# A change to a kernel

A Trainium2 kernel in raw Bass for eight cores. Each change is traced through the code before it is run; then its result is given, and at the end why.

## The inputs

From the reference program:

~~~python
D_MODEL = 1024
BATCH = 8
SEQ = 8192
DEPTH = 2
DEC_BATCH = 32
DEC_SEQ = 64
PAST_LEN = 4096
CHUNK = 64
MLP_CHUNK = 128
HEAD_DIM = 64
D_A = 512
N_HEADS_A = D_A // HEAD_DIM
D_B = 256
POOL_WINDOWS = (2, 4, 8, 16)
N_POOL_GROUPS = len(POOL_WINDOWS)
POOL_GROUP_DIM = D_B // N_POOL_GROUPS
POOL_STATE = max(POOL_WINDOWS) - 1
D_C = 256
N_HEADS_C = D_C // HEAD_DIM
CONV_W = 3
D_MIX = D_A + D_B + D_C
D_IN = 2 * D_A + D_B + 3 * D_C
D_FF = -(-8 * D_MODEL // (3 * 256)) * 256
ALPHA = (2 * DEPTH) ** 0.25
BETA = (8 * DEPTH) ** -0.25
LN_EPS = 1e-5
kernel_name = 'hybrid_stream_gmlp_pool_shortconv_step'
def setup_inputs(seed: int = 0) -> dict:
    key = jax.random.key(seed)
    ks = jax.random.split(key, 24)
    f32 = jnp.float32
    nrm = lambda k, shp, sc: jax.random.normal(k, shp, f32) * sc
    return {
        'x_prompt': nrm(ks[0], (BATCH, SEQ, D_MODEL), 1.0),
        'x_sample': nrm(ks[1], (DEC_BATCH, DEC_SEQ, D_MODEL), 1.0),
        'state_pool': nrm(ks[2], (DEPTH, DEC_BATCH, POOL_STATE, D_B), 1.0),
        'state_conv': nrm(ks[3], (DEPTH, DEC_BATCH, CONV_W - 1, D_C), 1.0),
        'ln_mix_g': 1.0 + nrm(ks[4], (DEPTH, D_MODEL), 0.02),
        'ln_mix_b': nrm(ks[5], (DEPTH, D_MODEL), 0.02),
        'w_in': nrm(ks[6], (DEPTH, D_MODEL, D_IN), D_MODEL ** -0.5),
        'v_norm_g': 1.0 + nrm(ks[7], (DEPTH, D_A), 0.02),
        'v_norm_b': nrm(ks[8], (DEPTH, D_A), 0.02),
        'w_spatial': nrm(ks[9], (DEPTH, N_HEADS_A, MLP_CHUNK, MLP_CHUNK), MLP_CHUNK ** -0.5),
        'b_spatial': 1.0 + nrm(ks[10], (DEPTH, N_HEADS_A, MLP_CHUNK), 0.02),
        'w_pool': nrm(ks[11], (DEPTH, N_POOL_GROUPS, POOL_GROUP_DIM, POOL_GROUP_DIM), POOL_GROUP_DIM ** -0.5),
        'pool_scale': 1.0 + nrm(ks[12], (DEPTH, D_B), 0.1),
        'conv_w': nrm(ks[13], (DEPTH, CONV_W, D_C), CONV_W ** -0.5),
        'w_out': nrm(ks[14], (DEPTH, D_MIX, D_MODEL), BETA * D_MIX ** -0.5),
        'ln_ffn_g': 1.0 + nrm(ks[15], (DEPTH, D_MODEL), 0.02),
        'ln_ffn_b': nrm(ks[16], (DEPTH, D_MODEL), 0.02),
        'w_gate': nrm(ks[17], (DEPTH, D_MODEL, D_FF), D_MODEL ** -0.5),
        'w_up': nrm(ks[18], (DEPTH, D_MODEL, D_FF), D_MODEL ** -0.5),
        'w_down': nrm(ks[19], (DEPTH, D_FF, D_MODEL), BETA * D_FF ** -0.5),
    }
~~~

## The kernel

This version passes the check below. Parts that the changes do not touch are left out, as marked.

~~~python
import contextlib
import math
import numpy as np
import concourse.bass as bass
import concourse.mybir as mybir
from concourse.bass_utils import run_bass_kernel_spmd
F32 = mybir.dt.float32
BF16 = mybir.dt.bfloat16
AF = mybir.ActivationFunctionType
ALU = mybir.AluOpType
D = 1024
DFF = 2816
NFC = 22
ALPHA = float(4 ** 0.25)
# ... lines 15 to 22 stand in the diff
        self.eng = eng
        self.fn = fn
        self.deps = []
# ... lines 26 to 29 left out
class Sched:
# ... lines 31 to 37 left out
    def add(self, eng, fn, reads=(), writes=(), dma_chan=None):
# ... lines 39 to 47 left out
        for k in reads:
            st = res.get(k)
            if st is None:
                st = res[k] = [{}, {}]
            for o in st[0].values():
                dep(o, True)
        for k in writes:
            st = res.get(k)
            if st is None:
                st = res[k] = [{}, {}]
# ... lines 58 to 64 left out
        for k in writes:
            st = res[k]
# ... lines 67 to 118 left out
    def emit(self, final_wait_eng="sp"):
# ... lines 120 to 133 left out
        with contextlib.ExitStack() as st:
            esem = {e: st.enter_context(nc.semaphore("s_" + e)) for e in self.ENGS}
            csem = {}
            for i, c in enumerate(chans):
                csem[c] = st.enter_context(nc.semaphore("c%d" % i))
# ... lines 139 to 143 left out
            def make(e):
                def body(eng):
                    for op in self.ops[e]:
                        todo = op.waits
                        for key, val in todo[:-1]:
                            eng.wait_ge(semof(key), val)
# ... lines 150 to 154 left out
                        elif op.sig > 0:
                            inst.then_inc(esem[op.eng], 1)
                    if e == final_wait_eng:
                        for c in chans:
                            eng.wait_ge(csem[c], 16 * self.chan_count[c])
# ... lines 160 to 163 left out
MAXC = 10
TW = MAXC * 128
def make_blocks():
    blocks = []
    for bi in range(8):
        subs = []
# ... lines 170 to 176 left out
def build():
    nc = bass.Bass("TRN2", target_bir_lowering=False)
    NP = 8192
    def din(name, shape):
        return nc.dram_tensor(name, shape, F32, kind="ExternalInput").ap()
    def dout(name, shape):
        return nc.dram_tensor(name, shape, F32, kind="ExternalOutput").ap()
    xp = din("xp", [NP, D])
    xs = din("xs", [256, D])
    spool = din("spool", [2, 60, 256])
    sconv = din("sconv", [2, 8, 256])
# ... lines 188 to 204 stand in the diff
    o_pool_s = dout("o_pool_s", [2, 60, 256])
    o_conv_p = dout("o_conv_p", [2, 2, 256])
    o_conv_s = dout("o_conv_s", [2, 8, 256])
    o_v = dout("o_v", [2, 256, 512])
    wbf = nc.dram_tensor("wbf", [2, NUNIT, 128, 2048], BF16).ap()
    sb = nc.alloc_sbuf_tensor
    ring = sb("ring", [128, NSLOT, 2048], BF16)
    xres = sb("xres", [128, MAXC, D], F32)
    xbf = sb("xbf", [128, 4, D], BF16)
    xT = sb("xT", [128, 8, TW], BF16)
    hid = sb("hid", [128, NFC * TW], BF16)
    sscr = sb("sscr", [128, 2, 512], F32)
    lng = sb("lng", [128, D], F32); lnbt = sb("lnbt", [128, D], F32)
    wsT = sb("wsT", [128, 32, 128], BF16)
    wpbd = sb("wpbd", [128, 4, 128], BF16)
    bmat = sb("bmat", [128, 8, 128], F32)
    idf = sb("idf", [128, 128], F32)
    idb = sb("idb", [128, 128], BF16)
    smalls = sb("smalls", [128, 240], F32)
    so = [0]
    def small(*shape):
        n = math.prod(shape)
        o = so[0]
        so[0] += n
        t = smalls[:, o:o + n]
        if len(shape) == 2:
            t = t.rearrange("p (a b) -> p a b", a=shape[0])
# ... lines 232 to 245 stand in the diff
    stin = sb("stin", [64, 2, 256], F32)
    ps = nc.alloc_psum_tensor("ps", [128, 8, 512], F32)
    SC0 = 12 * TW
    scr = hid[:, SC0:NFC * TW].bitcast(F32)
    def carve(o, w):
        return scr[:, o:o + w]
    xbuf = carve(0, 1056).rearrange("p (j t) -> p j t", j=2)
    pscr = carve(1056, 1056).rearrange("p (j t) -> p j t", j=2)
    zbuf = carve(2112, 1032).rearrange("p (j t) -> p j t", j=2)
    ybuf = carve(3144, 1024).rearrange("p (j t) -> p j t", j=2)
# ... lines 256 to 266 left out
    def cat(j, a, b):
        return hid[:, j * TW + a:j * TW + b]
    def hidv(f, a, b):
        return hid[:, f * TW + a:f * TW + b]
    def vn(c):
        return hid[:, 8 * TW + c * 512:8 * TW + (c + 1) * 512]
    def hid_alias(f):
# ... lines 274 to 278 left out
        lo, hi = (f - 12) * TW // 2, (f - 11) * TW // 2
        out = []
        for a, b, ks in SCK:
            if a < hi and b > lo:
                out += ks
# ... lines 284 to 290 stand in the diff
    def tick(tags=None, all_=False):
        i = 0
        while i < len(later):
            due, fn, tag = later[i]
            if all_ or due <= st["t"] or (tags is not None and tag in tags):
# ... lines 296 to 302 left out
    def alloc1():
        b = st["pb"] % 8
        st["pb"] += 1
        return b
    def alloc2():
        if st["pb"] % 2:
            st["pb"] += 1
        b = st["pb"] % 8
        st["pb"] += 2
        return b
    def PS(b):
# ... lines 314 to 364 stand in the diff
            emit_cast_load(n)
# ... lines 366 to 381 stand in the diff
        assert m == st["ld"], (m, st["ld"])
        if m < len(seq):
            emit_load(m)
        st["ld"] += 1
    def dram_rows(sub, c):
        src, dst = (xp, yp) if sub["kind"] == "p" else (xs, ys)
        r = sub["row"] + c * 128
# ... lines 389 to 397 stand in the diff
        st["xb"] += 1
        if s_ in held:
            tick(tags=[("xT", held[s_])])
        held[s_] = cc
        return s_
# ... lines 403 to 410 left out
    def fetch_one():
        sub, c, cc = fetch["list"][fetch["i"]]
        fetch["i"] += 1
        s_ = xslot(cc)
        src, _ = dram_rows(sub, c)
# ... lines 416 to 423 left out
    def need_xT(ccs):
        for cc in ccs:
            tick(tags=[("xT", cc)])
    def pdma(fn, reads=(), writes=()):
        ch = st["io"]
        st["io"] += 1
        return S.add("sp", fn, reads=list(reads), writes=list(writes), dma_chan=("pr", ch))
    pdma(lambda e: e.dma_start(out=idf[:], in_=ident), writes=["idf"])
    first = chunks_of(0)
    def cast_chunk(cc, lag):
        s_ = xslot(cc)
# ... lines 435 to 453 stand in the diff
    for n in range(12, NSLOT):
        emit_load(n)
# ... lines 456 to 464 stand in the diff
        S.add("sp", lambda e: e.dma_start(out=vng, in_=v_norm_g[l:l + 1, :].broadcast_to([128, 512])),
              writes=[("pscr", 0), ("pscr", 1)], dma_chan="pvg")
        S.add("sp", lambda e: e.dma_start(out=vnb, in_=v_norm_b[l:l + 1, :].broadcast_to([128, 512])),
              writes=[("pscr", 0), ("pscr", 1)], dma_chan="pvb")
    def load_ln(g, b, l):
        S.add("sp", lambda e: e.dma_start(out=lng[:], in_=g[l:l + 1, :].broadcast_to([128, D])),
# ... lines 471 to 538 stand in the diff
        lastsub = subs[-1]
        final = (bi == len(blocks) - 1 and l == 1)
        nxt_l = 1 - l
        def R(n):
# ... lines 543 to 549 stand in the diff
                                                          in1=vrs[:, cc - 1:cc + 1], op0=ALU.mult, op1=ALU.mult),
                  reads=[("vmv", cc - 1), ("vmv", cc), ("vrs", cc)], writes=[("vnm", cc)])
            for q in (c - 1, c):
                qq = sub["c0"] + q
                S.add("act", lambda e, qq=qq, b=banks[q]: e.activation(out=vn(qq), in_=ps[:, b, :], func=AF.Identity,
                                                                       scale=vrs[:, qq:qq + 1], bias=vnm[:, qq:qq + 1]),
                      reads=[PS(banks[q]), ("vrs", cc), ("vnm", cc)], writes=[("vn", qq)])
                if sub["kind"] == "s":
                    VG = [("pscr", 0), ("pscr", 1)]
                    S.add("dve", lambda e, q=q, qq=qq, b=banks[q]: e.scalar_tensor_tensor(
                        out=sscr[:, q % 2, :], in0=ps[:, b, :], scalar=vmv[:, qq, 0:1], in1=vng, op0=ALU.subtract, op1=ALU.mult),
                        reads=[("vmv", qq)] + VG, writes=[("sscr", q % 2), PS(banks[q])])
                    S.add("dve", lambda e, q=q, qq=qq: e.scalar_tensor_tensor(
                        out=vout[:, q, :], in0=sscr[:, q % 2, :], scalar=vrs[:, qq:qq + 1], in1=vnb, op0=ALU.mult, op1=ALU.add),
# ... lines 564 to 571 stand in the diff
                cc = sub["c0"] + c
                tick()
                need_xT([cc])
                b = banks[c] = alloc1()
                for kc in range(8):
# ... lines 577 to 583 stand in the diff
                if c % 2 == 0:
                    if pend is not None:
                        v_apply(sub, pend, banks)
                        pend = None
                    continue
# ... lines 589 to 594 left out
            v_apply(sub, pend, banks)
            if sample:
# ... lines 597 to 604 stand in the diff
            T = nch * 128
            t0 = c0 * 128
            nseg, seglen = (4, 64) if sample else (1, 512)
            var = 1 if sample else 0
            LP, LC = nseg * (15 + seglen), nseg * (2 + seglen)
            xk = [("xT", c0 + c) for c in range(nch)]
            lastu = sub is lastsub
# ... lines 612 to 615 left out
            def xb_valid(j):
                return xb_seg(j)[:, :, 15:]
            def z_valid(j, off=2):
                return z_seg(j)[:, :, off:off + seglen]
            def seg(ap2d):
# ... lines 621 to 655 stand in the diff
                    S.add("pe", lambda e, j=j, b=b: e.matmul(ps[:, b, 0:60], lhsT=stin[0:60, 0, j * 128:(j + 1) * 128], rhs=idf[0:60, 0:60],
                                                             start=True, stop=True),
                          reads=["stin", "idf"], writes=[PS(b)])
                    S.add("act", lambda e, j=j, b=b: e.copy(out=xb_seg(j)[:, :, 0:15], in_=ps[:, b, 0:60].rearrange("p (s q) -> p s q", s=4)),
                          reads=[PS(b)], writes=[("xbuf", j)])
                    b = alloc1()
                    S.add("pe", lambda e, j=j, b=b: e.matmul(ps[:, b, 0:8], lhsT=stin[0:8, 1, j * 128:(j + 1) * 128], rhs=idf[0:8, 0:8],
                                                             start=True, stop=True),
# ... lines 664 to 671 stand in the diff
            B = pscr[:, 1, :]
            AK, BK = ("pscr", 0), ("pscr", 1)
            def add(o, ok, a0, a1, ak):
                S.add("dve", lambda e: e.tensor_tensor(out=o, in0=a0, in1=a1, op=ALU.add), reads=ak, writes=[ok])
# ... lines 676 to 689 left out
            def pool0():
                X, XK = xbuf[:, 0, :], ("xbuf", 0)
                add(A[:, 1:LP], AK, X[:, 1:LP], X[:, 0:LP - 1], [XK])
                mac(B[:, 3:LP], BK, A[:, 1:LP - 2], msk[:, 0:1], A[:, 3:LP], [AK, "cst"])
                pool_diff(0)
            def pool1a():
                X, XK = xbuf[:, 1, :], ("xbuf", 1)
                add(A[:, 1:LP], AK, X[:, 1:LP], X[:, 0:LP - 1], [XK])
                add(B[:, 3:LP], BK, A[:, 3:LP], A[:, 1:LP - 2], [AK])
                add(A[:, 7:LP], AK, B[:, 7:LP], B[:, 3:LP - 4], [BK])
# ... lines 700 to 725 stand in the diff
                for j in range(2):
                    S.add("act", lambda e, j=j: e.copy(out=tl[:, j, 0:m1].rearrange("p (s q) -> p s q", s=nseg), in_=xb_seg(j)[:, :, seglen:seglen + 15]),
                          reads=[("xbuf", j)], writes=["tl"])
                    S.add("act", lambda e, j=j: e.copy(out=tl[:, j, 60:60 + m2].rearrange("p (s q) -> p s q", s=nseg), in_=z_seg(j)[:, :, seglen:seglen + 2]),
                          reads=[("zbuf", j)], writes=["tl"])
            def spatial(j):
                bz = alloc1()
# ... lines 733 to 741 left out
                nb = T // seglen if sample else nch
                wb = seglen if sample else 128
                S.add("dve", lambda e: e.scalar_tensor_tensor(
# ... lines 745 to 763 stand in the diff
                      reads=[("diff", j), "wpbd"], writes=[PS(b)])
# ... lines 765 to 777 stand in the diff
                    for j in range(2):
                        S.add("pe", lambda e, j=j, b=b, o=o, m=m: e.matmul(ps[0:m, b, j * 128:(j + 1) * 128], lhsT=tl[:, j, o:o + m], rhs=idf[:, :],
                                                                           start=True, stop=True),
                              reads=["tl", "idf"], writes=[PS(b)])
# ... lines 782 to 805 left out
        def stage_b(sub, c, cc, make_bf, store, lag):
            XK = ("xres", cc)
            S.add("dve", lambda e: e.scalar_tensor_tensor(out=xres[:, cc, :], in0=xres[:, cc, :], scalar=lneg[:, cc:cc + 1], in1=lng[:],
                                                          op0=ALU.add, op1=ALU.mult),
                  reads=[XK, ("lneg", cc), "lng"], writes=[XK])
            S.add("dve", lambda e: e.scalar_tensor_tensor(out=xres[:, cc, :], in0=xres[:, cc, :], scalar=lrs[:, cc:cc + 1], in1=lnbt[:],
                                                          op0=ALU.mult, op1=ALU.add),
                  reads=[XK, ("lrs", cc), "lnbt"], writes=[XK])
            if make_bf:
                s_ = xslot(cc)
                S.add("act", lambda e: e.copy(out=xbf[:, s_, :], in_=xres[:, cc, :]), reads=[XK], writes=[("xbf", s_)])
                after(lag, lambda: transpose_chunk(cc, s_), ("xT", cc))
            if store:
                dst = dram_rows(sub, c)[1]
                S.add("pool", lambda e: e.dma_start(out=dst, in_=xres[:, cc, :]), reads=[XK], dma_chan=("ys", cc))
                if bi + 1 < len(blocks):
                    for nsub, nc_, ncc in chunks_of(bi + 1):
                        if ncc == cc:
                            after(12.0, lambda a=(nsub, nc_, ncc): load_xres(*a))
        def proj_mm(sub, cc, un0, nk, src, src_key, last):
            tick()
            pb = alloc2()
            for k in range(nk):
                w = R(un0 + k // 2).rearrange("p (k n) -> p k n", k=2)[:, k % 2, :]
                for hf in range(2):
                    S.add("pe", lambda e, k=k, hf=hf, w=w: e.matmul(ps[:, pb + hf, :], lhsT=src(k, cc * 128, (cc + 1) * 128),
                                                                    rhs=w[:, hf * 512:(hf + 1) * 512], start=(k == 0), stop=(k == nk - 1)),
                          reads=[(src_key, k, sub["si"])] + RK(un0 + k // 2), writes=[PS(pb), PS(pb + 1)])
                    mm_time(512)
                if last and k % 2 == 1:
                    done(base + un0 + k // 2)
            return pb
# ... lines 838 to 849 stand in the diff
            stage_b(sub, c, cc, l == 0, l == 1, 9.0)
        def gu_block(sub, g, fi, nf):
            f = 4 * g + fi
            t0 = sub["c0"] * 128
            T = sub["nch"] * 128
            t1 = t0 + T
            si = sub["si"]
            xk = [("xT", sub["c0"] + c) for c in range(sub["nch"])]
            banks = []
            for wi in range(2):
                tick()
                b = alloc1()
                banks.append(b)
                for kc in range(8):
                    nk = 2 if nf == 4 else 4
                    un = U_GU0 + 4 * g + kc // nk
                    w = R(un)[:, wi * 1024:(wi + 1) * 1024].rearrange("p (k n) -> p k n", k=nk)[:, kc % nk, fi * 128:(fi + 1) * 128]
# ... lines 867 to 873 stand in the diff
                  reads=[PS(banks[1]), ("sscr", f % 2)], writes=[("hid", f, si)] + hid_alias(f))
        for sub in subs:
            if sub["kind"] == "s":
                load_vn(l)
            v_stage(sub)
# ... lines 879 to 903 stand in the diff
            for j in range(nu):
                done(base + U_GU0 + 4 * g + j)
            if g == 3 and l == 1 and bi + 1 < len(blocks):
                fetch["list"], fetch["i"] = chunks_of(bi + 1), 0
# ... lines 908 to 911 left out
        for i, (sub, c, cc) in enumerate(chs):
# ... lines 913 to 915 left out
    for bi in range(len(blocks)):
# ... lines 917 to 919 left out
    with nc.allow_non_contiguous_dma(reason="tiny per-partition parameter loads"):
        S.emit(final_wait_eng="sp")
    return nc
def _consts():
    cst = np.zeros((128, 34), np.float32)
    p = np.arange(128)
    up = (p >= 64)
    win = np.zeros((128, 2), np.float32)
    win[:, 0] = np.where(up, 4, 2)
    win[:, 1] = np.where(up, 16, 8)
    cst[:, 0:2] = 1.0 / win
    cst[:, 2:4] = up[:, None].astype(np.float32)
    for j in range(2):
# ... lines 933 to 945 stand in the diff
    for i in range(n_cores):
        m = dict(shared)
        m["xp"] = np.ascontiguousarray(xp[i])
        m["xs"] = np.ascontiguousarray(xs[4 * i:4 * i + 4].reshape(256, D))
# ... lines 950 to 961 left out
    return tuple(np.ascontiguousarray(a.astype(np.float32)) for a in (y_p, y_s, pp, pss, cp, cs, vs))
# ... lines 963 to 967 left out
~~~

## The check

Each version is built for the chip and then run in the instruction-level simulator with its race detector on. The run must end, and the outputs must be finite and agree with the reference within bounds. A version can fail by a data race, a semaphore race, a deadlock, NaN or inf, wrong values, a read of memory that it has not written, or a refusal by the build. The simulator fills memory that was never written with NaN and refuses most reads of bytes that still belong to an earlier tile.

## Change 1, to the kernel above

~~~diff
--- before.py
+++ after.py
@@ -15,8 +15,9 @@
 EPS = 1e-5
 NSLOT = 14
 NUNIT = 45
-U_V0, U_V1, U_XB, U_GC, U_H, U_U01, U_U23, U_GB, U_OUT0, U_GU0, U_DN0 = 0, 1, 2, 3, 4, 5, 6, 7, 8, 12, 34
+U_V, U_G, U_X, U_U, U_OUT0, U_GU0, U_DN0 = 0, 2, 4, 6, 8, 12, 34
 N_CORES = 8
+NCST = 66
 class _Op:
     __slots__ = ("eng", "fn", "deps", "is_dma", "chan", "sig", "idx", "waits", "vc")
     def __init__(self, eng, fn, is_dma, chan):
@@ -188,17 +189,12 @@
     ln_mix_g = din("ln_mix_g", [2, D]); ln_mix_b = din("ln_mix_b", [2, D])
     ln_ffn_g = din("ln_ffn_g", [2, D]); ln_ffn_b = din("ln_ffn_b", [2, D])
     v_norm_g = din("v_norm_g", [2, 512]); v_norm_b = din("v_norm_b", [2, 512])
-    w_in = din("w_in", [2, D, 2048])
-    w_spatial = din("w_spatial", [2, 8, 128, 128])
+    wun = din("wun", [2, NUNIT, 128, 2048])
+    wspT = din("wspT", [128, 2, 8, 128])
     b_spatial = din("b_spatial", [2, 8, 128])
     w_pool = din("w_pool", [2, 4, 64, 64])
-    pool_scale = din("pool_scale", [2, 256])
-    conv_w = din("conv_w", [2, 3, 256])
-    w_out = din("w_out", [2, D, D])
-    w_gate = din("w_gate", [2, D, DFF]); w_up = din("w_up", [2, D, DFF])
-    w_down = din("w_down", [2, DFF, D])
     ident = din("ident", [128, 128])
-    cst = din("cst", [128, 34])
+    cst = din("cst", [128, NCST])
     yp = dout("yp", [NP, D])
     ys = dout("ys", [256, D])
     o_pool_p = dout("o_pool_p", [2, 15, 256])
@@ -232,14 +228,14 @@
         elif len(shape) == 3:
             t = t.rearrange("p (a b c) -> p a b c", a=shape[0], b=shape[1])
         return t
-    cst_sb = small(34)
-    pscale = small(2, 2)
-    cw = small(2, 2, 3)
+    cst_sb = small(NCST)
+    pscale = cst_sb[:, 34:38].rearrange("p (l j) -> p l j", l=2)
+    cw = cst_sb[:, 38:50].rearrange("p (l j k) -> p l j k", l=2, j=2)
+    vgT = cst_sb[:, 50:58].rearrange("p (l j) -> p l j", l=2)
+    vbT = cst_sb[:, 58:66].rearrange("p (l j) -> p l j", l=2)
     mhalf = small(2)
     ptail = small(2, 2, 15)
     ctail = small(2, 2, 2)
-    vgT = small(2, 4)
-    vbT = small(2, 4)
     vst = small(2, 6)
     vmv = small(MAXC, 2)
     vrs, vnm, lsum, lneg, lsq, lrs = [small(MAXC) for _ in range(6)]
@@ -284,7 +280,7 @@
         return out
     HID_SCR = [("hid", f, s) for f in range(12, NFC) for s in range(3)]
     S = Sched(nc)
-    st = {"pb": 0, "ld": 0, "io": 0, "t": 0.0, "xb": 0}
+    st = {"pb": 0, "ld": 0, "io": 0, "t": 0.0, "xb": 0, "wb": False}
     later = []
     def after(us, fn, tag=None):
         later.append([st["t"] + us * 1000.0, fn, tag])
@@ -314,51 +310,12 @@
         return ("ps", b)
     def psb(b):
         return ps[:, b, :].bitcast(BF16).rearrange("p (k n) -> p k n", k=8)
-    UL = [("in", 512, 0, 4), ("in", 512, 4, 4)]
-    for c0 in (1024, 1536, 1792, 0, 256, 1280):
-        UL.append(("inF", c0))
-    for j in range(4):
-        UL.append(("out", j))
-    for g in range(5):
-        for j in range(4):
-            UL.append(("gu", g, j))
-    for j in range(2):
-        UL.append(("gu", 5, j))
-    for j in range(11):
-        UL.append(("down", j))
-    assert len(UL) == NUNIT
     blocks = make_blocks()
     seq = [(bi, l, ui) for bi in range(len(blocks)) for l in range(2) for ui in range(NUNIT)]
     def emit_cast_load(n):
         _, l, ui = seq[n]
         s_ = n % NSLOT
-        dst = ring[:, s_, :]
-        k = UL[ui]
-        jobs = []
-        if k[0] == "in":
-            _, c0, kc0, nk = k
-            src = w_in[l, kc0 * 128:(kc0 + nk) * 128, c0:c0 + 512].rearrange("(k p) n -> p k n", p=128)
-            jobs.append((dst.rearrange("p (k n) -> p k n", k=nk), src))
-        elif k[0] == "inF":
-            c0 = k[1]
-            src = w_in[l, :, c0:c0 + 256].rearrange("(k p) n -> p k n", p=128)
-            jobs.append((dst.rearrange("p (k n) -> p k n", k=8), src))
-        elif k[0] == "gu":
-            _, g, j = k
-            nf, nk = (4, 2) if g < 5 else (2, 4)
-            f0 = 4 * g
-            for wi, wsrc in enumerate((w_gate, w_up)):
-                src = wsrc[l, j * nk * 128:(j + 1) * nk * 128, f0 * 128:(f0 + nf) * 128].rearrange("(k p) n -> p k n", p=128)
-                jobs.append((dst[:, wi * 1024:(wi + 1) * 1024].rearrange("p (k n) -> p k n", k=nk), src))
-        else:
-            w = w_out if k[0] == "out" else w_down
-            j = k[1]
-            src = w[l, j * 256:(j + 1) * 256, :].rearrange("(k p) n -> p k n", p=128)
-            jobs.append((dst.rearrange("p (k n) -> p k n", k=2), src))
-        for wi, (d, s2) in enumerate(jobs):
-            S.add("pool", lambda e, d=d, s2=s2: e.dma_start(out=d, in_=s2),
-                  writes=[("ring", s_, wi)] if len(jobs) == 2 else [("ring", s_, 0), ("ring", s_, 1)],
-                  dma_chan=("cv", s_, wi))
+        S.add("pool", lambda e: e.dma_start(out=ring[:, s_, :], in_=wun[l, ui]), writes=[("ring", s_)], dma_chan=("cv", s_))
     def emit_load(n):
         bi, l, ui = seq[n]
         if bi == 0:
@@ -366,16 +323,16 @@
             return
         s_ = n % NSLOT
         S.add("sp", lambda e: e.dma_start(out=ring[:, s_, :], in_=wbf[l, ui]),
-              reads=[("wbf", l, ui)], writes=[("ring", s_, 0), ("ring", s_, 1)], dma_chan=("w", s_))
+              reads=[("wbf", l, ui)], writes=[("ring", s_)], dma_chan=("w", s_))
     kept = set()
     def use(n):
         assert n < st["ld"], (n, st["ld"])
         s_ = n % NSLOT
         bi, l, ui = seq[n]
-        if bi == 0 and n not in kept:
+        if bi == 0 and n not in kept and st["wb"]:
             kept.add(n)
             S.add("sp", lambda e: e.dma_start(out=wbf[l, ui], in_=ring[:, s_, :]),
-                  reads=[("ring", s_, 0), ("ring", s_, 1)], writes=[("wbf", l, ui)], dma_chan=("wb", s_))
+                  reads=[("ring", s_)], writes=[("wbf", l, ui)], dma_chan=("wb", s_))
         return s_
     def done(n):
         m = n + NSLOT
@@ -389,9 +346,9 @@
         return src[r:r + 128, :], dst[r:r + 128, :]
     def chunks_of(bi):
         return [(sub, c, sub["c0"] + c) for sub in blocks[bi] for c in range(sub["nch"])]
-    def load_xres(sub, c, cc):
+    def load_xres(sub, c, cc, eng="pool"):
         src, _ = dram_rows(sub, c)
-        S.add("pool", lambda e: e.dma_start(out=xres[:, cc, :], in_=src), writes=[("xres", cc)], dma_chan=("xl", cc))
+        S.add(eng, lambda e: e.dma_start(out=xres[:, cc, :], in_=src), writes=[("xres", cc)], dma_chan=("xl", cc, eng))
     held = {}
     def xslot(cc):
         s_ = st["xb"] % 4
@@ -435,19 +392,16 @@
         S.add("act", lambda e: e.copy(out=xbf[:, s_, :], in_=xres[:, cc, :]), reads=[("xres", cc)], writes=[("xbf", s_)])
         after(lag, lambda: transpose_chunk(cc, s_), ("xT", cc))
     S.add("dve", lambda e: e.memset(mhalf, -0.5), writes=["mhalf"])
-    load_xres(*first[0])
-    emit_load(0)
-    emit_load(1)
-    for i in (1, 2, 3):
-        load_xres(*first[i])
-    for n in (2, 3, 4, 5):
+    for i in range(4):
+        load_xres(*first[i], eng="sp")
+    for n in range(6):
         emit_load(n)
     load_xres(*first[4])
-    load_xres(*first[5])
-    emit_load(6)
-    load_xres(*first[6])
-    load_xres(*first[7])
-    for n in (7, 8, 9, 10, 11):
+    for n in (6, 7):
+        emit_load(n)
+    for i in (5, 6, 7):
+        load_xres(*first[i])
+    for n in (8, 9, 10, 11):
         emit_load(n)
     load_xres(*first[8])
     load_xres(*first[9])
@@ -456,9 +410,9 @@
     st["ld"] = NSLOT
     S.add("act", lambda e: e.copy(out=idb[:], in_=idf[:]), reads=["idf"], writes=["idb"])
     for i in range(4):
-        cast_chunk(i, 0.0)
+        cast_chunk(i, 1.7 * i)
     for i in range(4, 10):
-        after((14.0 if i < 8 else 40.0) + 2.0 * (i - 4), lambda i=i: cast_chunk(i, 3.0), ("xT", i))
+        after((16.0 if i < 8 else 40.0) + 2.0 * (i - 4), lambda i=i: cast_chunk(i, 3.0), ("xT", i))
     S.add("dve", lambda e: e.memset(ptail, 0.0), writes=["ptail0", "ptail1"])
     S.add("dve", lambda e: e.memset(ctail, 0.0), writes=["ctail0", "ctail1"])
     def load_vn(l):
@@ -471,68 +425,54 @@
               writes=["lng"], dma_chan="plg")
         S.add("sp", lambda e: e.dma_start(out=lnbt[:], in_=b[l:l + 1, :].broadcast_to([128, D])),
               writes=["lnbt"], dma_chan="plb")
+    def load_states(l):
+        S.add("sp", lambda e: e.dma_start(out=stin[0:60, 0, :], in_=spool[l]), writes=["stin"], dma_chan="si1")
+        S.add("sp", lambda e: e.dma_start(out=stin[0:8, 1, :], in_=sconv[l]), writes=["stin2"], dma_chan="si2")
     stA = hid[:, 0:4096].bitcast(F32).rearrange("p (h j) -> p h j", j=128)
     stP = hid[:, 4096:5120].bitcast(F32).rearrange("p (b j) -> p b j", j=128)
-    onesb = hid[:, 5120:5184]
-    catA = hid[:, 8 * TW + 2048:8 * TW + 4096].rearrange("p (h j) -> p h j", j=128)
+    stQ = hid[:, 5120:7168].bitcast(F32).rearrange("p (h j) -> p h j", j=64)
+    onesb = hid[:, 7168:7232]
     KA = [("cat", j, s) for j in range(4) for s in range(3)]
-    KP = [("cat", 4, s) for s in range(3)]
-    KC = [("vn", c) for c in range(4, 8)]
-    S.add("dve", lambda e: e.memset(stP, 0.0), writes=KP)
+    KP = [("cat", j, s) for j in (3, 4, 5) for s in range(3)]
+    S.add("dve", lambda e: e.memset(stP, 0.0), writes=["stP"])
     S.add("dve", lambda e: e.memset(onesb, 1.0), writes=["onesb"])
     pdma(lambda e: e.dma_start(out=cst_sb, in_=cst), writes=["cst"])
-    pdma(lambda e: e.dma_start(out=stA, in_=w_spatial.rearrange("l h i j -> i (l h) j")), writes=KA)
-    for l in range(2):
-        pdma(lambda e, l=l: e.dma_start(out=vgT[:, l, :], in_=v_norm_g[l].rearrange("(c p) -> p c", p=128)), writes=[("vgT", l)])
-        pdma(lambda e, l=l: e.dma_start(out=vbT[:, l, :], in_=v_norm_b[l].rearrange("(c p) -> p c", p=128)), writes=[("vbT", l)])
+    pdma(lambda e: e.dma_start(out=stA, in_=wspT.rearrange("j l h i -> j (l h) i")), writes=KA)
+    pdma(lambda e: e.dma_start(out=stQ[64:128, :, :], in_=wspT[0:64, :, :, 0:64].rearrange("j l h i -> j (l h) i")), writes=["stQ"])
     for l in range(2):
         bsrc = b_spatial[l].rearrange("(pr two) i -> two pr i", two=2)
         for hh in range(2):
             pdma(lambda e, hh=hh, l=l, bsrc=bsrc: e.dma_start(out=bmat[hh * 64:(hh + 1) * 64, l * 4:l * 4 + 4, :],
                                                               in_=bsrc[hh].unsqueeze(0).broadcast_to([64, 4, 128])), writes=[("bmat", l)])
-    for l in range(2):
-        for k in range(3):
-            pdma(lambda e, l=l, k=k: e.dma_start(out=cw[:, l, :, k], in_=conv_w[l, k].rearrange("(c p) -> p c", p=128)), writes=[("cw", l, k)])
     wpsrc = w_pool.rearrange("l (j gg) c e -> gg c (l j) e", gg=2)
     for gg in range(2):
-        pdma(lambda e, gg=gg: e.dma_start(out=stP[gg * 64:(gg + 1) * 64, :, gg * 64:(gg + 1) * 64], in_=wpsrc[gg]), reads=KP, writes=["stP%d" % gg])
-    for l in range(2):
-        pdma(lambda e, l=l: e.dma_start(out=pscale[:, l, :], in_=pool_scale[l].rearrange("(c p) -> p c", p=128)), writes=[("pscale", l)])
+        pdma(lambda e, gg=gg: e.dma_start(out=stP[gg * 64:(gg + 1) * 64, :, gg * 64:(gg + 1) * 64], in_=wpsrc[gg]), reads=["stP"], writes=["stP%d" % gg])
+    load_states(0)
     def setup_spatial():
-        for q in range(2):
-            l = q
-            S.add("act", lambda e, l=l: e.copy(out=catA[:, l * 8:(l + 1) * 8, :], in_=stA[:, l * 8:(l + 1) * 8, :]), reads=KA, writes=[("catA", l)] + KC)
-        S.add("act", lambda e: e.copy(out=wpbd[:], in_=stP), reads=KP + ["stP0", "stP1"], writes=["wpbd"])
         for l in range(2):
             s0, s1 = l * 16, l * 16 + 8
-            b = alloc1()
-            for h in range(8):
-                S.add("pe", lambda e, l=l, h=h, b=b: e.transpose(out=psb(b)[:, h, :], in_=catA[:, l * 8 + h, :], identity=idb[:]),
-                      reads=[("catA", l), "idb"] + KC, writes=[PS(b)])
-            S.add("act", lambda e, b=b, s0=s0: e.copy(out=wsT[:, s0:s0 + 8, :], in_=psb(b)), reads=[PS(b)], writes=[("wsT", s0)])
+            S.add("act", lambda e, l=l, s0=s0: e.copy(out=wsT[:, s0:s0 + 8, :], in_=stA[:, l * 8:(l + 1) * 8, :]), reads=KA, writes=[("wsT", s0)])
             S.add("dve", lambda e, s0=s0: e.memset(wsT[64:128, s0:s0 + 8, 0:64], 0.0), writes=[("wsT", s0)])
-            b2 = alloc1()
-            for h in range(8):
-                S.add("pe", lambda e, l=l, h=h, b2=b2: e.matmul(ps[64:128, b2, h * 64:(h + 1) * 64], lhsT=catA[0:64, l * 8 + h, 0:64],
-                                                                rhs=idb[0:64, 0:64], start=True, stop=True),
-                      reads=[("catA", l), "idb"] + KC, writes=[PS(b2)])
-            S.add("dve", lambda e, s1=s1: e.memset(wsT[:, s1:s1 + 8, :], 0.0), writes=[("wsT", s1)])
-            S.add("act", lambda e, b2=b2, s1=s1: e.copy(out=wsT[64:128, s1:s1 + 8, 64:128],
-                                                        in_=ps[64:128, b2, :].rearrange("p (h i) -> p h i", h=8)),
-                  reads=[PS(b2)], writes=[("wsT", s1)])
-            S.add("act", lambda e, s0=s0, s1=s1: e.copy(out=wsT[0:64, s1:s1 + 8, 0:64], in_=wsT[0:64, s0:s0 + 8, 0:64]),
-                  reads=[("wsT", s0)], writes=[("wsT", s1)])
             b3 = alloc1()
             for h in range(8):
-                S.add("pe", lambda e, l=l, h=h, b3=b3, s0=s0: e.matmul(ps[(h % 2) * 64:(h % 2) * 64 + 64, b3, (h // 2) * 128:(h // 2 + 1) * 128],
-                                                                      lhsT=onesb, rhs=wsT[:, s0 + h, :], start=True, stop=True),
+                S.add("pe", lambda e, h=h, b3=b3, s0=s0: e.matmul(ps[(h % 2) * 64:(h % 2) * 64 + 64, b3, (h // 2) * 128:(h // 2 + 1) * 128],
+                                                                 lhsT=onesb, rhs=wsT[:, s0 + h, :], start=True, stop=True),
                       reads=["onesb", ("wsT", s0)], writes=[PS(b3)])
             for j in range(4):
                 S.add("dve", lambda e, l=l, j=j, b3=b3: e.scalar_tensor_tensor(
                     out=bmat[:, l * 4 + j, :], in0=ps[:, b3, j * 128:(j + 1) * 128], scalar=vbT[:, l, j:j + 1], in1=bmat[:, l * 4 + j, :],
                     op0=ALU.mult, op1=ALU.add),
-                    reads=[PS(b3), ("vbT", l), ("bmat", l)], writes=[("bmat", l)])
-        S.add("dve", lambda e: e.memset(onesb[0:1, 0:1], 1.0), reads=["onesb"], writes=KP)
+                    reads=[PS(b3), "cst", ("bmat", l)], writes=[("bmat", l)])
+    def setup_rest():
+        S.add("act", lambda e: e.copy(out=wpbd[:], in_=stP), reads=["stP", "stP0", "stP1"], writes=["wpbd"])
+        for l in range(2):
+            s1 = l * 16 + 8
+            S.add("dve", lambda e, s1=s1: e.memset(wsT[:, s1:s1 + 8, :], 0.0), writes=[("wsT", s1)])
+            S.add("act", lambda e, l=l, s1=s1: e.copy(out=wsT[0:64, s1:s1 + 8, 0:64], in_=stA[0:64, l * 8:(l + 1) * 8, 0:64]),
+                  reads=KA, writes=[("wsT", s1)])
+            S.add("act", lambda e, l=l, s1=s1: e.copy(out=wsT[64:128, s1:s1 + 8, 64:128], in_=stQ[64:128, l * 8:(l + 1) * 8, :]),
+                  reads=["stQ"], writes=[("wsT", s1)])
+        S.add("dve", lambda e: e.memset(onesb[0:1, 0:1], 1.0), reads=["onesb"], writes=["onesb", "stQ", "stP", "stP0", "stP1"] + KP)
     def block_layer(bi, l, base):
         subs = blocks[bi]
         chs = chunks_of(bi)
@@ -543,7 +483,7 @@
             return ring[:, use(base + n), :]
         def RK(n):
             s_ = (base + n) % NSLOT
-            return [("ring", s_, 0), ("ring", s_, 1)]
+            return [("ring", s_)]
         def v_apply(sub, c, banks):
             cc = sub["c0"] + c
             S.add("dve", lambda e: e.scalar_tensor_tensor(out=vnm[:, cc - 1:cc + 1], in0=vmv[:, cc - 1:cc + 1, 0], scalar=-1.0,
@@ -564,8 +504,8 @@
                         reads=[("sscr", q % 2), ("vrs", cc)] + VG, writes=["vout"])
         def v_stage(sub):
             sample = sub["kind"] == "s"
-            w0 = R(U_V0).rearrange("p (k n) -> p k n", k=4)
-            w1 = R(U_V1).rearrange("p (k n) -> p k n", k=4)
+            w0 = R(U_V).rearrange("p (k n) -> p k n", k=4)
+            w1 = R(U_V + 1).rearrange("p (k n) -> p k n", k=4)
             banks = {}
             pend = None
             for c in range(sub["nch"]):
@@ -577,7 +517,7 @@
                     w = (w0 if kc < 4 else w1)[:, kc % 4, :]
                     S.add("pe", lambda e, cc=cc, kc=kc, b=b, w=w: e.matmul(ps[:, b, :], lhsT=xT[:, kc, cc * 128:(cc + 1) * 128], rhs=w,
                                                                            start=(kc == 0), stop=(kc == 7)),
-                          reads=[("xT", cc)] + RK(U_V0 if kc < 4 else U_V1), writes=[PS(b)])
+                          reads=[("xT", cc)] + RK(U_V + kc // 4), writes=[PS(b)])
                     mm_time(512)
                 S.add("dve", lambda e, c=c, b=b: e.bn_stats(out=vst[:, c % 2, :], in_=ps[:, b, :]), reads=[PS(b)], writes=[("vst", c % 2)])
                 S.add("dve", lambda e, c=c, cc=cc: e.bn_aggr(out=vmv[:, cc, :], in_=vst[:, c % 2, :]), reads=[("vst", c % 2)], writes=[("vmv", cc)])
@@ -597,8 +537,8 @@
                 S.add("sp", lambda e: e.dma_start(out=o_v[l].rearrange("(c p) d -> p c d", p=128), in_=vout),
                       reads=["vout"], dma_chan="ov")
             if sub is lastsub:
-                done(base + U_V0)
-                done(base + U_V1)
+                done(base + U_V)
+                done(base + U_V + 1)
         def f_stage(sub):
             sample = sub["kind"] == "s"
             nch, c0, si = sub["nch"], sub["c0"], sub["si"]
@@ -621,35 +561,22 @@
                 return ap2d.rearrange("p (s q) -> p s q", s=nseg)
             def fm_group(un, j):
                 tick()
-                w = R(un).rearrange("p (k n) -> p k n", k=8)
+                ws = [R(un + i).rearrange("p (k n) -> p k n", k=4) for i in range(2)]
                 b = alloc1()
                 for kc in range(8):
-                    S.add("pe", lambda e, kc=kc, b=b, w=w: e.matmul(ps[:, b, 0:T], lhsT=w[:, kc, j * 128:(j + 1) * 128], rhs=xT[:, kc, t0:t0 + T],
-                                                                    start=(kc == 0), stop=(kc == 7)),
-                          reads=xk + RK(un), writes=[PS(b)])
+                    w = ws[kc // 4][:, kc % 4, j * 128:(j + 1) * 128]
+                    S.add("pe", lambda e, kc=kc, w=w: e.matmul(ps[:, b, 0:T], lhsT=w, rhs=xT[:, kc, t0:t0 + T], start=(kc == 0), stop=(kc == 7)),
+                          reads=xk + RK(un + kc // 4), writes=[PS(b)])
                     mm_time(T)
                 return b
-            if sample:
-                S.add("sp", lambda e: e.dma_start(out=stin[0:60, 0, :], in_=spool[l]), writes=["stin"], dma_chan="si1")
-                S.add("sp", lambda e: e.dma_start(out=stin[0:8, 1, :], in_=sconv[l]), writes=["stin2"], dma_chan="si2")
-            else:
+            if not sample:
+                S.add("act", lambda e: e.copy(out=zbuf[:, :, 0:2], in_=ctail[:, l, :, :]), reads=["ctail%d" % l],
+                      writes=[("zbuf", 0), ("zbuf", 1)] + (HID_SCR if sub["si"] == 0 else []))
                 S.add("act", lambda e: e.copy(out=xbuf[:, :, 0:15], in_=ptail[:, l, :, :]), reads=["ptail%d" % l],
-                      writes=[("xbuf", 0), ("xbuf", 1)] + (HID_SCR if sub["si"] == 0 else []))
-                S.add("act", lambda e: e.copy(out=zbuf[:, :, 0:2], in_=ctail[:, l, :, :]), reads=["ctail%d" % l],
-                      writes=[("zbuf", 0), ("zbuf", 1)])
+                      writes=[("xbuf", 0), ("xbuf", 1)])
             for j in range(2):
-                b = fm_group(U_XB, j)
-                S.add("act", lambda e, j=j, b=b: e.copy(out=xb_valid(j), in_=seg(ps[:, b, 0:T])), reads=[PS(b)], writes=[("xbuf", j)])
-            if lastu:
-                done(base + U_XB)
-            if not sample:
-                S.add("act", lambda e: e.copy(out=ptail[:, l, :, :], in_=xbuf[:, :, T:T + 15]), reads=[("xbuf", 0), ("xbuf", 1)],
-                      writes=["ptail%d" % l])
-            for j in range(2):
-                b = fm_group(U_GC, j)
+                b = fm_group(U_G, j)
                 S.add("act", lambda e, j=j, b=b: e.copy(out=z_valid(j), in_=seg(ps[:, b, 0:T])), reads=[PS(b)], writes=[("zbuf", j)])
-            if lastu:
-                done(base + U_GC)
             if sample:
                 for j in range(2):
                     b = alloc1()
@@ -664,8 +591,8 @@
                           reads=["stin2", "idf"], writes=[PS(b)])
                     S.add("act", lambda e, j=j, b=b: e.copy(out=z_seg(j)[:, :, 0:2], in_=ps[:, b, 0:8].rearrange("p (s q) -> p s q", s=4)),
                           reads=[PS(b)], writes=[("zbuf", j)])
-            if bi == 0 and l == 0 and sub["si"] == 0:
-                setup_spatial()
+                if l == 0:
+                    load_states(1)
             rw = cst_sb[:, 0:2]
             msk = cst_sb[:, 2:4]
             A = pscr[:, 0, :]
@@ -700,26 +627,38 @@
             def pool1b():
                 mac(B[:, 15:LP], BK, A[:, 7:LP - 8], msk[:, 1:2], A[:, 15:LP], [AK, "cst"])
                 pool_diff(1)
-            CWK = [("cw", l, 0), ("cw", l, 1), ("cw", l, 2)]
+            CWK = ["cst"]
             def conv(j):
                 ZK, YK = ("zbuf", j), ("ybuf", j)
                 yv = seg(ybuf[:, j, 0:T])
                 for k in (1, 2):
                     mac(yv, YK, z_valid(j, k), cw[:, l, j, k:k + 1], yv, [ZK, YK] + CWK)
-            pool0()
-            pool1a()
             for j in range(2):
-                b = fm_group(U_H, j)
+                b = fm_group(U_G, 2 + j)
                 S.add("dve", lambda e, j=j, b=b: e.tensor_tensor(out=z_valid(j), in0=z_valid(j), in1=seg(ps[:, b, 0:T]), op=ALU.mult),
                       reads=[PS(b), ("zbuf", j)], writes=[("zbuf", j)])
                 S.add("act", lambda e, j=j: e.activation(out=seg(ybuf[:, j, 0:T]), in_=z_valid(j, 0), func=AF.Copy, scale=cw[:, l, j, 0:1]),
                       reads=[("zbuf", j)] + CWK, writes=[("ybuf", j)])
-            if lastu:
-                done(base + U_H)
             if not sample:
                 S.add("act", lambda e: e.copy(out=ctail[:, l, :, :], in_=zbuf[:, :, T:T + 2]), reads=[("zbuf", 0), ("zbuf", 1)],
                       writes=["ctail%d" % l])
-            pool1b()
+            conv(0)
+            conv(1)
+            for j in range(2):
+                b = fm_group(U_X, j)
+                S.add("act", lambda e, j=j, b=b: e.copy(out=xb_valid(j), in_=seg(ps[:, b, 0:T])), reads=[PS(b)], writes=[("xbuf", j)])
+            if not sample:
+                S.add("act", lambda e: e.copy(out=ptail[:, l, :, :], in_=xbuf[:, :, T:T + 15]), reads=[("xbuf", 0), ("xbuf", 1)],
+                      writes=["ptail%d" % l])
+            pool0()
+            for j in range(2):
+                b = fm_group(U_X, 2 + j)
+                S.add("dve", lambda e, j=j, b=b: e.tensor_tensor(out=cat(6 + j, t0, t0 + T), in0=ybuf[:, j, 0:T], in1=ps[:, b, 0:T], op=ALU.mult),
+                      reads=[PS(b), ("ybuf", j)], writes=[("cat", 6 + j, si)])
+            pool1a()
+            if bi == 0 and l == 0 and sub["si"] == 0:
+                setup_spatial()
+                setup_rest()
             states = sample or sub["last"]
             m1, m2 = 15 * nseg, 2 * nseg
             if states:
@@ -745,19 +684,19 @@
                     out=sscr[:, j % 2, 0:T].rearrange("p (c i) -> p c i", c=nb),
                     in0=ps[:, bz, 0:T].rearrange("p (c i) -> p c i", c=nb), scalar=vgT[:, l, j:j + 1],
                     in1=bmat[:, l * 4 + j:l * 4 + j + 1, 0:wb].broadcast_to([128, nb, wb]), op0=ALU.mult, op1=ALU.add),
-                    reads=[PS(bz), ("bmat", l), ("vgT", l)], writes=[("sscr", j % 2)])
+                    reads=[PS(bz), ("bmat", l), "cst"], writes=[("sscr", j % 2)])
             def u_part(j):
-                un = U_U01 if j < 2 else U_U23
-                bu = fm_group(un, j % 2)
-                if lastu and j % 2 == 1:
-                    done(base + un)
+                bu = fm_group(U_U, j)
                 S.add("dve", lambda e: e.tensor_tensor(out=cat(j, t0, t0 + T), in0=sscr[:, j % 2, 0:T], in1=ps[:, bu, 0:T], op=ALU.mult),
                       reads=[PS(bu), ("sscr", j % 2)], writes=[("cat", j, si)])
             for j in range(4):
                 spatial(j)
                 u_part(j)
-                if j in (1, 2):
-                    conv(j - 1)
+                if j == 1:
+                    pool1b()
+            if lastu:
+                for un in range(U_G, U_OUT0):
+                    done(base + un)
             for j in range(2):
                 b = alloc1()
                 S.add("pe", lambda e, j=j, b=b: e.matmul(ps[:, b, 0:T], lhsT=wpbd[:, l * 2 + j, :], rhs=diff[:, j, 0:T], start=True, stop=True),
@@ -765,13 +704,7 @@
                 mm_time(T)
                 S.add("act", lambda e, j=j, b=b: e.activation(out=cat(4 + j, t0, t0 + T), in_=ps[:, b, 0:T], func=AF.Identity,
                                                               scale=pscale[:, l, j:j + 1]),
-                      reads=[PS(b), ("pscale", l)], writes=[("cat", 4 + j, si)])
-            for j in range(2):
-                b = fm_group(U_GB, j)
-                S.add("dve", lambda e, j=j, b=b: e.tensor_tensor(out=cat(6 + j, t0, t0 + T), in0=ybuf[:, j, 0:T], in1=ps[:, b, 0:T], op=ALU.mult),
-                      reads=[PS(b), ("ybuf", j)], writes=[("cat", 6 + j, si)])
-            if lastu:
-                done(base + U_GB)
+                      reads=[PS(b), "cst"], writes=[("cat", 4 + j, si)])
             if states:
                 for o, m, dst, key in ((0, m1, sttm, "sttm"), (60, m2, sttm2, "sttm2")):
                     b = alloc1()
@@ -838,12 +771,16 @@
         owed = []
         def pay():
             while owed:
-                stage_b(*owed.pop(0), True, False, 12.0)
-        def out_chunk(sub, c, cc, last):
-            pb = proj_mm(sub, cc, U_OUT0, 8, cat, "cat", last)
+                stage_b(*owed.pop(0))
+        def out_chunk(i):
+            sub, c, cc = chs[i]
+            left = len(chs) - 1 - i
+            pb = proj_mm(sub, cc, U_OUT0, 8, cat, "cat", left == 0)
             stage_a(cc, pb)
             pay()
-            owed.append((sub, c, cc))
+            owed.append((sub, c, cc, True, False, {0: 11.0, 1: 9.0, 2: 7.0}.get(left, 5.5)))
+            if left == 0:
+                pay()
         def down_chunk(sub, c, cc, last):
             pb = proj_mm(sub, cc, U_DN0, NFC, hidv, "hid", last)
             stage_a(cc, pb)
@@ -867,7 +804,6 @@
                     S.add("pe", lambda e, kc=kc, b=b, w=w: e.matmul(ps[:, b, 0:T], lhsT=w, rhs=xT[:, kc, t0:t1], start=(kc == 0), stop=(kc == 7)),
                           reads=xk + RK(un), writes=[PS(b)])
                     mm_time(T)
-            pay()
             S.add("act", lambda e: e.activation(out=sscr[:, f % 2, 0:T], in_=ps[:, banks[0], 0:T], func=AF.Silu),
                   reads=[PS(banks[0])], writes=[("sscr", f % 2)])
             S.add("dve", lambda e: e.tensor_tensor(out=hidv(f, t0, t1), in0=sscr[:, f % 2, 0:T], in1=ps[:, banks[1], 0:T], op=ALU.mult),
@@ -879,25 +815,13 @@
             f_stage(sub)
             if bi == 0 and l == 0 and sub["si"] == 0:
                 load_ln(ln_mix_g, ln_mix_b, 0)
-        plan = [("o", i) for i in range(7)] + [("g", 0), ("o", 7)]
-        fi = 1
-        for i in range(8, len(chs)):
-            plan += [("g", fi), ("o", i)]
-            fi += 1
-        plan += [("g", i) for i in range(fi, 4)]
-        for kind, i in plan:
-            if kind == "o":
-                out_chunk(*chs[i], i == len(chs) - 1)
-            else:
-                need_xT(range(4))
-                gu_block(subs[0], 0, i, 4)
-                if i == fi:
-                    after(4.0, lambda: load_ln(ln_ffn_g, ln_ffn_b, l))
+                st["wb"] = True
+        for i in range(len(chs)):
+            out_chunk(i)
+        after(6.0, lambda: load_ln(ln_ffn_g, ln_ffn_b, l))
         for g in range(6):
             nf, nu = (4, 4) if g < 5 else (2, 2)
             for sub in subs:
-                if g == 0 and sub["si"] == 0:
-                    continue
                 need_xT([sub["c0"] + c for c in range(sub["nch"])])
                 for fi in range(nf):
                     gu_block(sub, g, fi, nf)
@@ -933,13 +857,39 @@
         for t in range(15):
             cst[:, 4 + 15 * j + t] = 1.0 / np.minimum(t + 1, win[:, j])
     return cst
-_WNAMES = ["ln_mix_g", "ln_mix_b", "ln_ffn_g", "ln_ffn_b", "v_norm_g", "v_norm_b", "w_in", "w_spatial", "b_spatial",
-           "w_pool", "pool_scale", "conv_w", "w_out", "w_gate", "w_up", "w_down"]
+_WNAMES = ["ln_mix_g", "ln_mix_b", "ln_ffn_g", "ln_ffn_b", "v_norm_g", "v_norm_b", "b_spatial", "w_pool"]
+def _tiles(w):
+    l, k, n = w.shape
+    return w.reshape(l, k // 128, 128, n).transpose(0, 2, 1, 3).reshape(l, 128, -1)
+def _units(inputs, f):
+    w_in, w_out = f(inputs["w_in"]), f(inputs["w_out"])
+    w_gate, w_up, w_down = f(inputs["w_gate"]), f(inputs["w_up"]), f(inputs["w_down"])
+    u = np.empty((2, NUNIT, 128, 2048), np.float32)
+    col = {U_V: np.r_[512:1024], U_G: np.r_[1536:2048], U_X: np.r_[1024:1536], U_U: np.r_[0:512]}
+    for u0, cols in col.items():
+        for i in range(2):
+            u[:, u0 + i] = _tiles(w_in[:, i * 512:(i + 1) * 512][:, :, cols])
+    for j in range(4):
+        u[:, U_OUT0 + j] = _tiles(w_out[:, j * 256:(j + 1) * 256])
+    for g in range(6):
+        nf, nk = (4, 2) if g < 5 else (2, 4)
+        for j in range(8 // nk):
+            for wi, w in enumerate((w_gate, w_up)):
+                u[:, U_GU0 + 4 * g + j, :, wi * 1024:(wi + 1) * 1024] = _tiles(w[:, j * nk * 128:(j + 1) * nk * 128, g * 512:g * 512 + nf * 128])
+    for j in range(11):
+        u[:, U_DN0 + j] = _tiles(w_down[:, j * 256:(j + 1) * 256])
+    return u
+def _columns(v, nc_):
+    return v.reshape(2, nc_, 128).transpose(2, 0, 1).reshape(128, 2 * nc_)
 def make_in_maps(inputs, n_cores):
     f = lambda a: np.ascontiguousarray(np.asarray(a, dtype=np.float32))
     shared = {k: f(inputs[k]) for k in _WNAMES}
+    shared["wun"] = _units(inputs, f)
+    shared["wspT"] = np.ascontiguousarray(f(inputs["w_spatial"]).transpose(3, 0, 1, 2))
     shared["ident"] = np.eye(128, dtype=np.float32)
-    shared["cst"] = _consts()
+    cwt = f(inputs["conv_w"]).reshape(2, 3, 2, 128).transpose(3, 0, 2, 1).reshape(128, 12)
+    shared["cst"] = np.ascontiguousarray(np.concatenate([_consts(), _columns(f(inputs["pool_scale"]), 2), cwt, _columns(f(inputs["v_norm_g"]), 4),
+                                                         _columns(f(inputs["v_norm_b"]), 4)], 1))
     xp = f(inputs["x_prompt"]); xs = f(inputs["x_sample"])
     sp = f(inputs["state_pool"]); sc = f(inputs["state_conv"])
     maps = []
~~~

### Trace

1. The hunks, in order.
- Constants: unit indices become `U_V, U_G, U_X, U_U = 0, 2, 4, 6`; `NCST = 66`.
- Inputs: `wun` and `wspT` replace the raw weights; `cst` widens to 66.
- Smalls: `pscale`, `cw`, `vgT`, `vbT` become views of `cst_sb`.
- `emit_cast_load`: one DMA per unit, key `("ring", s_)`, channel `("cv", s_)`. `use` stores to `wbf` only if `st["wb"]`.
- `load_xres` takes an engine; its channel key gains that engine. Start order and lags move.
- `load_states`, `stQ`, new keys `stP`/`stQ`/`KP`; setup is split into `setup_spatial` and `setup_rest`.
- `f_stage`: gate units first, then x units; `pool1b`, `conv`, the cat 6/7 products and the `done` calls move.
- `out_chunk`/`pay`: no interleaving with `gu_block`.
- Host: `_units`, `_columns`, `wspT`, concatenated `cst`.

2. Do the packed units hold what the matmuls read? The old list had XB at column 1024, GC 1536, H 1792, U 0 and 256, GB 1280. `U_G` packs 1536:2048, so j 0,1 is GC and `fm_group(U_G, 2 + j)` is H. `U_X` packs 1024:1536: j 0,1 is XB, and j 2,3 starts at 1280, GB. `U_U` packs 0:512. `_tiles` on a (2,512,512) slice gives p, k, n with 4*512 = 2048, matching `rearrange("p (k n) -> p k n", k=4)`, with kc//4 picking the unit. Out and down rows are 256 by 1024, k=2. Gate/up: g=0 gives nk=2, nf=4, 2*512 = 1024 per half; g=5 gives units 32, 33 and columns 2560:2816. All of 0..44 is filled, so `np.empty` leaves nothing behind. These agree.

3. Columns of `cst`: 34 + 4 + 12 + 8 + 8 = 66. `cwt` goes (l,k,j,p) to (p,l,j,k), the order of `"p (l j k)"`. `_columns` gives (p,l,j). The former separate smalls took 4+12+8+8 = 32 on top of 34, also 66, so `smalls` does not grow. Every changed reader carries `"cst"`, and `CWK = ["cst"]` covers the convolution. Closed.

4. The cast DMA is fp32 to bf16 on `pool`. The Trainium skill's DMA page ties casts to GpSimd issue, so this is legal; `load_xres(..., eng="sp")` is fp32 to fp32 and needs no cast. A second load on `("cv", s_)` writes `("ring", s_)`, so it waits for readers that themselves waited for the first load. Two in flight on one semaphore, the hazard the skill warns of, cannot occur. `("xl", cc, "sp")` is used once per chunk, and its block 1 successor on the pool channel writes the same `("xres", cc)` key. Channels shrink: 28 cv become 14, the pr channels fall from 21 to 10, xl grows from 10 to 14.

5. Could a unit miss its `wbf` copy and be read by block 1 unwritten? `st["wb"] = True` follows `f_stage` of sub 0 in block 0, layer 0. Chunks 0..9 are loaded for block 0 with `xres` capacity 10, and a sub has at most 512 columns, so later subs exist. Each of them calls `R(U_V)`, `R(U_V + 1)` and, in `fm_group`, both units of every pair. `n not in kept` still holds then, so units 0..7 are stored. Units from 8 on are first used with the flag true. Layer 1 runs wholly with it true. Block 1 loads read `("wbf", l, ui)`. Closed.

6. Ring accounting. `done` asserts `m == st["ld"]`. Start ld = 14. `v_stage` of the last sub does 0, 1: ld 16. The last `f_stage` does `range(U_G, U_OUT0)` = 2..7: ld 22. Out does 8..11: ld 26. Group 0 uses 12..15, below 26. A middle case, group 3 of a layer: its units 24..27 are covered, ld being 38 after groups 0..2. The last, down unit 44, ends at base+59. Before the delayed `done`, the highest unit needed is 7, below 14. No assertion trips.

7. Setup memory in `hid`, TW = 1280. `stA` 0:4096 lies in cat 0..3; `stP` 4096:5120 in cat 3; `stQ` 5120:7168 in cat 4 and 5; `onesb` 7168:7232 in cat 5. The new question: the cat 6/7 product is now issued before setup. Cat 6 begins at 7680, past 7232, so it touches none of them. `vn` begins at 10240.
The cat 3, 4, 5 writes must follow setup reads. The closing memset writes `["onesb", "stQ", "stP", "stP0", "stP1"] + KP`, so it waits for the PE reads of `onesb`, the Scalar reads of `stP` and `stQ`, and the DMAs. Later writers of cat 3..5 carry a KP key and wait for it. Cat 0..2 writers wait for the `reads=KA` copies. Closed.

8. Setup values. `wspT` is (j,l,h,i), so `stA` is already transposed. The zeroing of `wsT[64:128, s0:s0 + 8, 0:64]` remains and precedes the `onesb` sums through `("wsT", s0)`. The old sample lower block was W[i,j] for i,j < 64 moved to partitions 64..127; `stQ[64:128]` loads `wspT[0:64, ..., 0:64]`, the same values. Only the written half of `stQ` is read. `(l h)` merges evenly: strides 1024 and 128 with 8 heads. `setup_rest` is issued before `spatial(0)` and before the `wpbd` matmul. The two halves of bank b3 sit in different quadrants, each matmul complete in itself.

9. Scratch reuse across layers. Zone keys `HID_SCR` move from the `xbuf` copy to the `zbuf` copy, now first on Scalar. That copy waits for the down matmuls' reads; `xbuf` and `ybuf` writes come later on Scalar, which the skill calls strict FIFO. Vector's writes to `pscr` and `diff` follow reads of `xbuf`. For cat 6/7, which overlay hidden rows 6 and 7, the product reads a PSUM bank written by a later matmul; the skill states that matmuls complete in program order, so the old down reads are finished. Closed.

10. Order inside `f_stage`. Product into `zbuf`, tap 0 by activation, `ctail` copy, then `conv(0)`, `conv(1)`: all linked by `zbuf`/`ybuf` keys, and the cat product follows the convolution. The sample's state columns of `zbuf` are placed before tap 0 reads them; those of `xbuf` before `pool0`. `pool1a` leaves A in `pscr[:, 0]`; between it and `pool1b` run setup, tail copies, `spatial` and `u_part` for 0 and 1, whose printed writes go to `wsT`, `bmat`, `tl`, `sscr`, cat. A survives. `diff` row 1 is ready before the `wpbd` matmul. The tail copies still read the product in `zbuf`. The body of `pool_diff` is left out, but it is unchanged and called through the same keys.

11. `load_states(0)` fills `stin` at start; `load_states(1)` comes in the sample sub of layer 0 after the four PE reads and writes `stin`, `stin2`, so it waits for them. Layer 1 then reads state 1. The second `si1` DMA cannot overlap the first.

12. The out phase. `owed` entries have six fields, matching `stage_b`. `left == 0` pays the last, so every mix LN read is recorded before the deferred `load_ln(ln_ffn_g, ...)`. It falls due after 6 µs of modelled time; one `gu_block` at T=512 is 16 matmuls of about 0.2 µs, so it is issued within the first blocks of g = 0, long before down. `need_xT` still guards sub 0 at g = 0. `xslot` flushes the older chunk's transpose before reusing a slot.

13. Setup lags: `cast_chunk(i, 1.7 * i)` postpones transposes, but `v_stage` calls `need_xT([cc])` before each chunk. Chunk 4's cast, due at 16 µs, takes slot 0 after chunk 0 was transposed. Emission remains sequential, each wait naming only earlier operations, so no cycle appears.

14. Weighing: no fault found in values, keys, channels or ring counts. The riskiest new access is `stQ`/`onesb` lying over cat 4 and 5; it is closed by the final memset with `+ KP`. Left-out helper bodies leave a small residue. The forecast is a pass.

Verdict before the run: it passes the check (chance of passing: 88 in 100).

### Result

The version passed the check. It also gave the right result on a Trainium2 chip.

## Why change 1 passed

A near version failed with a data race:

~~~text
RaceCondition: Single-core race (core 0)
WRITE(hid) without proper synchronization with prior op READ(hid) which is Activation instruction #34, but this WRITE is only synchronized with Activation instructions through #31.
Prior Instruction I-27776 : ACT TensorCopy wait:S[c22]>=16 out=[dt.bfloat16@wpbd_set:[[512, 128], [1, 512]]] in=[dt.float32@hid_set+2048:[[14080, 128], [1, 512]]]  update:S[s_act]++1
Current Instruction I-30600 : DVE TensorTensor wait:S[s_dve]>=52 out=[dt.bfloat16@hid_set+3840:[[28160, 128], [1, 512]]] in=[dt.float32@sscr_set+512:[[1024, 128], [1, 512]], dt.float32@ps_set+2560:[[4096, 128], [1, 512]]] op=AluOpType.mult  update:S[s_dve]++1
~~~

From that version to this one:

~~~diff
--- before.py
+++ after.py
@@ -349,5 +349,5 @@
     def load_xres(sub, c, cc, eng="pool"):
         src, _ = dram_rows(sub, c)
-        S.add(eng, lambda e: e.dma_start(out=xres[:, cc, :], in_=src), writes=[("xres", cc)], dma_chan=("xl", cc))
+        S.add(eng, lambda e: e.dma_start(out=xres[:, cc, :], in_=src), writes=[("xres", cc)], dma_chan=("xl", cc, eng))
     held = {}
     def xslot(cc):
@@ -659,4 +659,5 @@
             if bi == 0 and l == 0 and sub["si"] == 0:
                 setup_spatial()
+                setup_rest()
             states = sample or sub["last"]
             m1, m2 = 15 * nseg, 2 * nseg
@@ -697,6 +698,4 @@
                 for un in range(U_G, U_OUT0):
                     done(base + un)
-            if bi == 0 and l == 0 and sub["si"] == 0:
-                setup_rest()
             for j in range(2):
                 b = alloc1()
~~~

The staging buffers in `hid` lie under the `cat` rows: `stP` is elements 4096 to 5120, and `cat(3, 0, 512)` is 3840 to 4352. The `wpbd` copy reads under `"stP"`, `"stP0"`, `"stP1"`, while `u_part` writes under `("cat", 3, 0)`. No shared key orders them. The closing memset in `setup_rest`, which writes the staging keys `+ KP`, joins the two. It helps only if it is added before `u_part(3)`. Here `setup_rest()` follows `setup_spatial()`, ahead of the `spatial`/`u_part` loop.

The near version added it after that loop. Its message fits exactly: I-27776 reads `hid_set+2048` in float32, which is bf16 element 4096, into `wpbd`. I-30600 is the Vector product written at `hid_set+3840`, the start of `cat(3, 0, 512)`, synchronized with Activation only through #31, not #34. That message names the pair. Also, `u_part` 0 to 3 would then be recorded before the `reads=KA` copies in `setup_rest`, so those copies would read overwritten `stA`; no message shows this (not run).

The deciding rule comes from the code: dependencies follow key names and the order of `S.add`. The message confirms the missing wait. The other line that differs, the `load_xres` channel key, concerns loads into `xres` and touches neither access in the message.

The trace in hindsight. The forecast was right. Steps 7 and 8 decided it: step 7 names the memset `+ KP` that holds back cat 3 to 5 writers, and step 8 notes that `setup_rest` is "issued before `spatial(0)`". The memset also stood in the near version, so that placement is half of the protection; step 14 credits only the memset and names cat 4 and 5, while the reported overlap was `stP` with cat 3.

Step 10 is false where its "printed writes go to `wsT`, `bmat`, `tl`, `sscr`, cat": `setup_rest` also writes `wpbd` and `onesb`, and PSUM banks are written. None touches A, so its conclusion stands. Step 1 calls `KP` new, but it existed before; the change widens it from `cat` 4 to `cat` 3, 4 and 5. Step 7 uses the widened list, so nothing follows from the slip.

Step 10 rested partly on the left-out `pool_diff`, step 14 on helper bodies; the pass settles both for this version.

To carry over. When setup code that reads staging data aliased under a later buffer is moved, and only a closing write carries both sets of keys, check that this write is added before the first writer of the aliased rows.
